# A change to a kernel

A Trainium2 kernel in Tile. Each change is traced through the code before it is run; then its result is given, and at the end why.

## The inputs

From the reference program:

~~~python
D_MODEL = 1024
BATCH = 1
SEQ = 512
DEPTH = 1
SB_HEADS = 16
SB_HEAD_DIM = 64
SB_WIDTH = SB_HEADS * SB_HEAD_DIM
RET_HEADS = 4
RET_QK_DIM = 256
RET_V_DIM = 2 * RET_QK_DIM
RET_QK_WIDTH = RET_HEADS * RET_QK_DIM
RET_V_WIDTH = RET_HEADS * RET_V_DIM
N_BRANCH = 2
BLOCK = 128
D_FF = -(-8 * D_MODEL // (3 * 256)) * 256
ROPE_BASE = 10000.0
EPS = 1e-6
N_MOD = 6
IN_SPLITS = (SB_WIDTH, 2 * SB_WIDTH, 3 * SB_WIDTH,
             3 * SB_WIDTH + RET_QK_WIDTH,
             3 * SB_WIDTH + 2 * RET_QK_WIDTH,
             3 * SB_WIDTH + 2 * RET_QK_WIDTH + RET_V_WIDTH,
             3 * SB_WIDTH + 2 * RET_QK_WIDTH + 2 * RET_V_WIDTH)
IN_WIDTH = 3 * SB_WIDTH + 2 * RET_QK_WIDTH + 2 * RET_V_WIDTH + N_BRANCH * D_MODEL
kernel_name = 'hybrid_stickbreaking_retention_block'
_drawn_inputs = setup_inputs
def setup_inputs(seed: int = 0) -> dict:
    key = jax.random.key(seed)
    ks = jax.random.split(key, 14)
    def nrm(k, shape, fan_in):
        return jax.random.normal(k, shape, jnp.float32) * (fan_in ** -0.5)
    x = jax.random.normal(ks[0], (BATCH, SEQ, D_MODEL), jnp.float32)
    c = jax.random.normal(ks[1], (BATCH, D_MODEL), jnp.float32)
    w_ada = nrm(ks[2], (DEPTH, D_MODEL, N_MOD * D_MODEL), D_MODEL)
    b_ada = 0.02 * jax.random.normal(ks[3], (DEPTH, N_MOD * D_MODEL), jnp.float32)
    g_norm1 = 1.0 + 0.02 * jax.random.normal(ks[4], (DEPTH, D_MODEL), jnp.float32)
    w_in = nrm(ks[5], (DEPTH, D_MODEL, IN_WIDTH), D_MODEL)
    b_branch = 0.02 * jax.random.normal(ks[6], (DEPTH, N_BRANCH * D_MODEL), jnp.float32)
    w_proj_sb = nrm(ks[7], (DEPTH, SB_WIDTH, D_MODEL), SB_WIDTH)
    w_proj_ret = nrm(ks[8], (DEPTH, RET_V_WIDTH, D_MODEL), RET_V_WIDTH)
    w_out = nrm(ks[9], (DEPTH, D_MODEL, D_MODEL), D_MODEL)
    g_norm2 = 1.0 + 0.02 * jax.random.normal(ks[10], (DEPTH, D_MODEL), jnp.float32)
    w_ffn_in = nrm(ks[11], (DEPTH, D_MODEL, 2 * D_FF), D_MODEL)
    w_ffn_out = nrm(ks[12], (DEPTH, D_FF, D_MODEL), D_FF)
    g_final = 1.0 + 0.02 * jax.random.normal(ks[13], (D_MODEL,), jnp.float32)
    return {'x': x, 'c': c, 'w_ada': w_ada, 'b_ada': b_ada, 'g_norm1': g_norm1,
            'w_in': w_in, 'b_branch': b_branch, 'w_proj_sb': w_proj_sb,
            'w_proj_ret': w_proj_ret, 'w_out': w_out, 'g_norm2': g_norm2,
            'w_ffn_in': w_ffn_in, 'w_ffn_out': w_ffn_out, 'g_final': g_final}
def setup_inputs(seed=0):
    import zlib
    import numpy as np
    out = dict(_drawn_inputs(seed))
    spreads = {}
    factors = {'g_norm1': 4.474, 'b_branch': 8.0, 'g_norm2': 4.448, 'g_final': 2.784}
    for name, (base, spread) in spreads.items():
        noise = np.random.default_rng([zlib.crc32(name.encode()), seed]).standard_normal(out[name].shape)
        drawn = base * np.exp(spread * noise) if base else spread * noise
        out[name] = jnp.asarray(drawn.astype(out[name].dtype))
    for name, factor in factors.items():
        out[name] = (out[name] * factor).astype(out[name].dtype)
    return out
~~~

## The kernel

This version passes the check below. Parts that the changes do not touch are left out, as marked.

~~~python
from contextlib import ExitStack
import numpy as np
import concourse.bacc as _bacc
import concourse.bass as bass
import concourse.tile as tile
from concourse import mybir
from concourse._compat import with_exitstack
from concourse.bass_utils import run_bass_kernel_spmd
F32 = mybir.dt.float32
F32R = mybir.dt.float32r
I32 = mybir.dt.int32
AF = mybir.ActivationFunctionType
ALU = mybir.AluOpType
PSUM = bass.MemoryType.PSUM
DRAM = bass.MemoryType.DRAM
P = 128
D = 1024
S = 512
KT = D // P
SBH = 16
HD = 64
RH = 4
RK = 256
RV = 512
DFF = 2816
NF = DFF // P
EPS = 1e-6
WCOLS = 1024
C_Q, C_K, C_V = 0, 1024, 2048
C_RQ, C_RK, C_RV, C_RG, C_BR = 3072, 4096, 5120, 7168, 9216
PE_SHIFT = (0,)
FF_CHUNKS = ((0, 1), (1, 2), (3, 2), (5, 2), (7, 2), (9, 2))
def weight_plan():
    plan = []
    def add(key, src, r0, nk, cols):
        plan.append((key, src, r0, nk, cols))
    def rng(a, n):
        return [(a, n)]
# ... lines 39 to 76 left out
BUFS = dict(raw=3, araw=2, whi=4, wlo=4, h=8, q=8, v=4, s=8, qp=2, o=8, t=7, ps=4, z=3, av=1, sm=12)
PLAN = weight_plan()
WIDX = {e[0]: n for n, e in enumerate(PLAN)}
ADA = (
# ... lines 81 to 86 left out
GEO = ((0, 0, 0, 512), (1, 0, 128, 384), (2, 0, 256, 256), (2, 256, 384, 128))
SEG = ((0, 1, 384, 896), (1, 2, 0, 0), (2, 1, 0, 512), (3, 0, 0, 0))
TGEO = ((0, 0), (1, 0), (2, 0), (1, 384))
TBANKW = (512, 512, 256)
# ... lines 91 to 100 left out
):
    nc = tc.nc
    cpool = ctx.enter_context(tc.tile_pool(name="cpool", bufs=1))
    wpool = ctx.enter_context(tc.tile_pool(name="wpool", bufs=1))
    apool = ctx.enter_context(tc.tile_pool(name="apool", bufs=1))
    pspool = ctx.enter_context(tc.tile_pool(name="pspool", bufs=8, space=PSUM))
    dpool = ctx.enter_context(tc.tile_pool(name="dpool", bufs=1, space=DRAM))
    uid = [0]
    def nm(s):
        uid[0] += 1
        return f"{s}_{uid[0]}"
    def ps():
        return pspool.tile([P, S], F32, tag="ps", bufs=BUFS["ps"], name=nm("ps"))
    def psa():
        return pspool.tile([P, S], F32, tag="av", bufs=BUFS["av"], name=nm("av"))
    def psz():
        return pspool.tile([P, S], F32, tag="z", bufs=BUFS["z"], name=nm("z"))
    def pair(tag):
        return apool.tile([P, 2, S], F32R, tag=tag, bufs=BUFS[tag], name=nm(tag))
    def tmp():
        return apool.tile([P, S], F32, tag="t", bufs=BUFS["t"], name=nm("t"))
    def otile():
        return apool.tile([P, S], F32, tag="o", bufs=BUFS["o"], name=nm("o"))
    def small(n, dt=F32):
        return cpool.tile([P, n], dt, tag=f"sm{n}{dt}", bufs=BUFS["sm"], name=nm("sm"))
    def f(ap):
        return ap.bitcast(F32)
    NCON = P + 48
    con = cpool.tile([P, NCON], F32, name="con")
    def table(src):
        t = wpool.tile([P, WCOLS], F32, tag="wlo", bufs=BUFS["wlo"], name=nm("table"))
        nc.sync.dma_start(t[:, : src.shape[1]], src)
        return t
    sm = cpool.tile([P, SM_N], F32, name="sm")
    cact = wpool.tile([P, D], F32, tag="whi", bufs=BUFS["whi"], name="cact")
    nc.sync.dma_start(sm, smalls)
    xpairs = [apool.tile([P, 2 * S], F32, tag="q", bufs=BUFS["q"], name=nm("x")) for _ in range(KT // 2)]
# ... lines 138 to 144 left out
    ones = cpool.tile([P, P], F32, name="ones")
    nc.vector.memset(ones, 1.0)
    eps = cpool.tile([P, 1], F32, name="eps")
    nc.vector.memset(eps, EPS)
    shifts = cpool.tile([P, KT], F32, name="shifts")
# ... lines 150 to 152 left out
    mod = cpool.tile([P, 48], F32, name="mod")
    ccol, g1b = mod[:, 0:KT], mod[:, KT : 2 * KT]
    negones = cpool.tile([P, P], F32R, name="negones")
    nc.vector.tensor_scalar_mul(negones, ones, -1.0)
    def load_raw(src, n, tag="raw"):
        raw = wpool.tile([P, WCOLS], F32, tag=tag, bufs=BUFS[tag], name=nm(tag))
        nc.sync.dma_start(raw[:, :n], src[:, :n])
        return raw
    def split(dst_hi, dst_lo, src, scale=1.0, eng=None):
        nc.scalar.activation(dst_hi, src, AF.Copy, scale=scale)
        if isinstance(scale, float) and scale == 1.0:
            return (eng or nc.vector).tensor_sub(dst_lo, src, f(dst_hi))
        return nc.vector.scalar_tensor_tensor(
            dst_lo, src, scale, f(dst_hi), op0=ALU.mult, op1=ALU.subtract
        )
    last_low = [None]
    due = []
    def weight(key, adding=False):
        idx = WIDX[key]
        _, _, _, nk, cols = PLAN[idx]
        nc_cols = sum(n for _, n in cols)
        n = nk * nc_cols
        raw = load_raw(wp[idx], n)
        hi = wpool.tile([P, WCOLS], F32R, tag="whi", bufs=BUFS["whi"], name=nm("whi"))
        lo = wpool.tile([P, WCOLS], F32R, tag="wlo", bufs=BUFS["wlo"], name=nm("wlo"))
        if adding:
            nc.scalar.activation(hi[:, :n], raw[:, :n], AF.Copy)
            low_dma(wp[idx][:, :n], hi[:, :n], lo[:, :n])
        else:
            last_low[0] = split(hi[:, :n], lo[:, :n], raw[:, :n])
        v = lambda t: t[:, :n].rearrange("p (k c) -> p k c", k=nk)
        return v(hi), v(lo)
    def mm(o, lhs, rhs, start, stop):
        return nc.tensor.matmul(o, lhs, rhs, start=start, stop=stop, skip_group_check=True).ins
    def mm3(o, lh, ll, rh, rl, start, stop):
        mm(o, lh, rh, start, False)
        mm(o, lh, rl, False, False)
        mm(o, ll, rh, False, stop)
    def gemm(o, w, acts, start=True, stop=True, t0=0, t1=S, ks=None):
        hi, lo = w
        n = len(acts)
        for k in ks or range(n):
            a = acts[k]
            ah, al = a if isinstance(a, tuple) else (a[:, 0, :], a[:, 1, :])
            mm3(o, hi[:, k, :], lo[:, k, :], ah[:, t0:t1], al[:, t0:t1],
                start and k == 0, stop and k == n - 1)
            if k == 2 and due:
                due.pop()()
    def ada_raw(n, tag):
        raws = []
        for half in range(2):
            raw = (apool if tag == "s" else wpool).tile([P, D], F32, tag=tag, bufs=BUFS[tag], name=nm(tag))
            nc.sync.dma_start(raw, wada[2 * n + half])
            raws.append(raw)
        return raws
    def ada(n, raws):
        pair_cols = []
        for raw, c in zip(raws, ADA[n]):
            col = small(1)
            nc.vector.scalar_tensor_tensor(
                raw, raw, 1.0, cact, op0=ALU.mult, op1=ALU.mult, accum_out=col
            )
            nc.vector.tensor_add(mod[:, c : c + 1], col, sm[:, SM_BADA + c : SM_BADA + c + 1])
            pair_cols.append(mod[:, c : c + 1])
        return pair_cols
    def gain(scale, g):
        a = small(1)
        nc.vector.scalar_tensor_tensor(a, scale, 1.0, g, op0=ALU.add, op1=ALU.mult)
        return a
    def sumsq(x, acc, eng=None):
        sq = tmp()[:, : x.shape[-1]]
        nc.scalar.activation(sq, x, AF.Square)
        if acc is None:
            return sq
        (eng or nc.vector).tensor_add(acc, acc, sq)
        return acc
    def colsum(o, sq, first=True, last=True):
        for b in range(4):
            mm(o[:, b : b + 1], sq[:, b * P : (b + 1) * P], ones[:, 0:1],
               first and b == 0, last and b == 3)
# ... lines 233 to 250 left out
    def rsqrt_act(v):
        y, t, w = (small(4)[:, : v.shape[-1]] for _ in range(3))
        nc.scalar.activation(w, v, AF.Ln)
        nc.scalar.activation(y, w, AF.Exp, scale=-0.5)
        nc.vector.scalar_tensor_tensor(t, y, -0.5, y, op0=ALU.mult, op1=ALU.mult)
        nc.vector.tensor_mul(t, t, v)
        nc.vector.scalar_tensor_tensor(y, t, 1.5, y, op0=ALU.add, op1=ALU.mult)
        return y, 1.0
    HALVES = (slice(0, 256), slice(256, 512))
    def rsqrt_rows(o, out):
        both = tmp()
        y, t = both[:, 0:256], both[:, 256:512]
        nc.scalar.activation(t, o, AF.Ln, scale=1.0 / D, bias=eps)
        nc.scalar.activation(y, t, AF.Exp, scale=-0.5)
        nc.vector.scalar_tensor_tensor(t, y, -0.5 / D, y, op0=ALU.mult, op1=ALU.mult)
        nc.vector.scalar_tensor_tensor(t, o, D * EPS, t, op0=ALU.add, op1=ALU.mult)
        nc.vector.scalar_tensor_tensor(out, t, 1.5, y, op0=ALU.add, op1=ALU.mult)
    def sigmoid_tables():
        return tc.keep_in_program_order(nc.scalar.preload_act_table_set("sigmoid_and_others"))
    def ln_exp_tables():
        return tc.keep_in_program_order(
            nc.scalar.preload_act_table_set("natural_log_exp_and_others")
        )
    last_diag = [None]
    def bcast(yc, o=None):
        y, cst = yc
        o = o or psz()
        for b in range(4):
            dg = cpool.tile([P, P], F32, tag="diag", bufs=3, name=nm("diag"))
            last_diag[0] = nc.vector.tensor_scalar(
                dg, ident, y[:, b : b + 1], cst, op0=ALU.mult, op1=ALU.mult
            )
            mm(o[:, b * P : (b + 1) * P], ones, dg, b == 0, b == 3)
        return o
    def rms(o, n):
        v = small(4)
        nc.vector.tensor_scalar(v, o[:, 0:4], 1.0 / n, EPS, op0=ALU.mult, op1=ALU.add)
        return rsqrt_act(v)
    def modulated(x, r, a, sh):
        xn = tmp()
        nc.vector.tensor_mul(xn, x, r)
        nc.scalar.activation(xn, xn, AF.Identity, bias=sh, scale=a)
        h = pair("h")
        split(h[:, 0, :], h[:, 1, :], xn)
        return h
    def ada_load(n):
        res = {}
        for half in (1, 0) if n == 0 else (0, 1):
            raw = apool.tile([P, D], F32, tag="s", bufs=BUFS["s"], name=nm("sraw"))
            nc.sync.dma_start(raw, wada[2 * n + half])
            res[half] = raw
        return res
    def start_weight(kt):
        raw = load_raw(wp[WIDX[("start", kt)]], WCOLS)
        hi = wpool.tile([P, WCOLS], F32R, tag="whi", bufs=BUFS["whi"], name=nm("whi"))
        lo = wpool.tile([P, WCOLS], F32R, tag="wlo", bufs=BUFS["wlo"], name=nm("wlo"))
        return raw, hi, lo
# ... lines 308 to 311 left out
    nc.sync.dma_start(con[:, P:], consts[:, P:NCON])
    cols_, mods, ts, hs = {}, {}, {}, []
    def dot(n, half):
        col = small(1)
        raw = raws[n][half]
        nc.vector.scalar_tensor_tensor(
            raw, raw, 1.0, cact, op0=ALU.mult, op1=ALU.mult, accum_out=col
        )
        cols_[n, half] = col
    def dot_pe(n):
        o = ps()
        for k in range(KT):
            mm(o[:, 0:64], raws[n][0][:, k * P : (k + 1) * P], ccol[:, k : k + 1].to_broadcast([P, 64]),
               k == 0, k == KT - 1)
        cols_[n, 0] = o[:, 0:1]
    def mod_shift(n):
        sh = shifts[:, n : n + 1] if n else small(1)
        b = SM_BADA + n
        nc.scalar.activation(sh, cols_[n, 0], AF.Identity, bias=sm[:, b : b + 1])
        mods[n, 0] = sh
    def mod_gain(n):
        a = small(1)
        nc.scalar.activation(a, cols_[n, 1], AF.Identity, bias=g1b[:, n : n + 1],
                             scale=sm[:, SM_G1 + n : SM_G1 + n + 1])
        mods[n, 1] = a
    def w_hi(n):
        raw, hi, _ = wts[n]
        nc.scalar.activation(hi, raw, AF.Copy)
    def w_lo(n):
        raw, hi, lo = wts[n]
        nc.vector.tensor_sub(lo, raw, f(hi))
    ALL = slice(0, S)
    def h_t(n, hv=ALL):
        if n == len(ts):
            ts[n] = otile()
        nc.vector.scalar_tensor_tensor(ts[n][:, hv], xts[n][:, hv], mods[n, 1], r1[:, hv],
                                       op0=ALU.mult, op1=ALU.mult)
    def h_hi(n, hv=ALL):
        if n == len(hs):
            hs.append(pair("h"))
        nc.scalar.activation(hs[n][:, 0, hv], ts[n][:, hv], AF.Identity, bias=mods[n, 0])
    def h_lo(n):
        nc.vector.scalar_tensor_tensor(
            hs[n][:, 1, :], ts[n], mods[n, 0], f(hs[n][:, 0, :]), op0=ALU.add, op1=ALU.subtract
        )
    with tc.manual_schedule(engines={nc.vector.engine, nc.scalar.engine, nc.tensor.engine}):
        nc.scalar.preload_act_table_set("natural_log_exp_and_others")
        busy = ps()
        def keep_busy(n, busy=busy):
            for _ in range(n):
                mm(busy, negones, negones[:, 0:1].to_broadcast([P, S]), True, True)
# ... lines 363 to 377 left out
        sq = {}
        for j in range(KT):
# ... lines 380 to 386 left out
            if j == 1:
                nc.vector.tensor_copy(cact[:, 0:S], cb[0])
            elif j == 6:
                nc.scalar.activation(cact[:, S:], cb[1], AF.Copy)
        s0, s1 = (psz()[:, 0:256] for _ in range(2))
        h0, h1 = HALVES
        def column_sums(o, hv, js):
            for j in js:
                mm(o, ones, sq[j][:, hv], j == 5, j == 7)
# ... lines 396 to 410 left out
        nc.scalar.activation(ts[0][:, h1], ts[0][:, h1], AF.Identity, bias=mods[0, 0])
        hs.append(pair("h"))
        w_hi(1)
        qk_ps = [ps() for _ in range(3)] + [psa()]
        v_ps = [ps()] + [psz() for _ in range(3)]
        def qk_products(w, act, hv, start=False, stop=False, banks=range(4)):
            for i in banks:
                mm(qk_ps[i][:, hv], w[:, i * P : (i + 1) * P], act[:, hv], start, stop)
        def v_products(act, w, blocks, start=False, stop=False):
            for b in blocks:
                mm(v_ps[b], act[:, b * P : (b + 1) * P], w[:, 512:], start, stop)
        for kt in range(KT):
# ... lines 423 to 427 left out
                dot(nx, 0)
            if kt:
                h_lo(kt)
            raw, hi, lo = wts[kt]
            ah, al = hs[kt][:, 0, :], hs[kt][:, 1, :]
            z = kt == KT - 1
            if kt == 0:
                for n, hv in enumerate(HALVES):
                    qk_products(raw, ts[0], hv, n == 0)
                    v_products(ts[0], raw, (2 * n, 2 * n + 1), True)
            elif z:
                for b in range(4):
                    v_products(ah, hi, (b,))
                    v_products(ah, lo, (b,))
                    v_products(al, hi, (b,), False, True)
                for i in range(4):
                    qk_products(hi, ah, ALL, banks=(i,))
                    qk_products(lo, ah, ALL, banks=(i,))
                    qk_products(hi, al, ALL, False, True, banks=(i,))
            else:
                qk_products(hi, ah, ALL)
                qk_products(lo, ah, ALL)
                if nx + 1 in PE_SHIFT:
                    dot_pe(nx + 1)
                v_products(ah, hi, range(4))
                v_products(ah, lo, range(4))
                qk_products(hi, al, ALL, False, z)
                v_products(al, hi, range(4), False, z)
            if kt == 5:
                nc.scalar.activation(hs[0][:, 0, :], ts[0], AF.Copy)
            elif z:
                nc.vector.tensor_sub(hs[0][:, 1, :], ts[0], f(hs[0][:, 0, :]))
            if nx < KT:
                dot(nx, 1)
                mod_shift(nx)
                mod_gain(nx)
                h_t(nx)
                h_hi(nx)
                w_lo(nx)
            if nx + 1 < KT:
                w_hi(nx + 1)
    rope = table(consts[:, NCON : NCON + 2 * S])
    cosT, sinT = rope[:, 0:S], rope[:, S : 2 * S]
    o_sb = [None] * 8
    sbq, sbk, sbv = {}, {}, {}
    def sb_qk_store(p, qp, kp):
        qhl, khl = pair("qp"), pair("qp")
        split(qhl[:, 0, :], qhl[:, 1, :], qp, 0.125)
        split(khl[:, 0, :], khl[:, 1, :], kp)
        kt_ = pair("q")
        for hf in range(2):
            r = slice(hf * HD, hf * HD + HD)
            qt = pair("q")
            nc.sync.dma_start(f(qt[0:HD]), f(qhl[r]))
            nc.sync.dma_start(f(qt[HD:P]), f(qhl[r]))
            nc.sync.dma_start(f(kt_[0:HD, hf, :]), f(khl[r, 0, :]))
            nc.sync.dma_start(f(kt_[HD:P, hf, :]), f(khl[r, 1, :]))
            sbq[2 * p + hf] = qt
            sbk[2 * p + hf] = kt_[:, hf, :]
    def sb_qk(p):
        qp, kp = ps(), ps()
        gemm(qp, weight(("sq", p)), hs)
        gemm(kp, weight(("sk", p)), hs)
        low = last_low[0]
        sb_qk_store(p, qp, kp)
        return low
    def causal(t, c):
        ap = t[:, :, c : c + P]
        nc.gpsimd.affine_select(
            ap, ap, pattern=[[0, 2], [1, P]], compare_op=ALU.is_ge, fill=0.0, base=0, channel_multiplier=-1
        )
    def sticks():
        sets = []
        for _ in range(2):
            big, rest = [raw_quarter("s") for _ in range(2)], tmp()
            for t in big:
                nc.gpsimd.memset(t[:, 511:1024:512], 0.0)
                nc.gpsimd.memset(t[:, 895:896], 0.0)
            nc.gpsimd.memset(rest[:, 255:512:256], 0.0)
            sets.append((big[0], rest[:, 0:256], big[1], rest[:, 256:512]))
        return sets
    def sb_front(h):
        q, k = sbq[h], sbk[h]
        z = [psz(), psz(), psz()]
        for i, bank, c, _ in reversed(SEG):
            w = (i + 1) * P
            for n in range(2):
                head_pe[h] = mm(z[bank][:, c : c + w], q[:, n, i * P : (i + 1) * P], k[:, 0:w],
                                n == 0 and c == 0, n == 1)
        n4, n1, b4, b1 = stick_sets[h % 2]
        for segs in ((3,), (2, 0), (1,)):
            for (t4, t1), scale in (((n4, n1), -1.0), ((b4, b1), 1.0)):
                for i, bank, c, at in (SEG[i] for i in segs):
                    w = (i + 1) * P - 1
                    t = t1 if i == 1 else t4
                    nc.scalar.activation(t[:, at : at + w], z[bank][:, c : c + w], AF.Sigmoid, scale=scale)
        return n4, n1, b4, b1
    def sb_scan(n4, n1, b4, b1):
        for n, b, d in ((n4, b4, diag), (n1, b1, diag[:, 640:896])):
            w = n.shape[-1]
            nc.vector.tensor_tensor_scan(n[:, ::-1], n[:, ::-1], d[:, ::-1], 0.0, op0=ALU.mult, op1=ALU.max)
            nc.vector.tensor_mul(b[:, 0 : w - 1], b[:, 0 : w - 1], n[:, 1:w])
    def sb_turn(n4, n1, b4, b1):
        at = [ps(), ps(), psa()]
        for i, _, _, a in reversed(SEG):
            t = b1 if i == 1 else b4
            for j in range(i + 1):
                bank, c = TGEO[j]
                c += (i - j) * P
                nc.tensor.transpose(at[bank][:, c : c + P], t[:, a + j * P : a + (j + 1) * P], ident)
        avs = {}
        for bank in (1,0,2):
            w = TBANKW[bank]
            avs[bank] = hl = pair("s")
            ins = split(hl[:, 0, :w], hl[:, 1, :w], at[bank][:, :w])
        return avs, ins
    def sb_out(h, avs):
# ... lines 545 to 559 left out
    def sb_sums():
        while late_sums:
            dst, own, u, u2 = late_sums.pop()
            nc.vector.tensor_add(dst[own], u[own], u2[own])
    head_pe = {}
    def rotary(p1, p2):
        res = []
        for c1, c2, op in ((cosT, sinT, ALU.subtract), (sinT, cosT, ALU.add)):
            m1, m2 = tmp(), tmp()
            nc.vector.tensor_mul(m1, p1, c1)
            nc.vector.tensor_mul(m2, p2, c2)
            nc.vector.tensor_tensor(m1, m1, m2, op=op)
            hl = pair("q")
            split(hl[:, 0, :], hl[:, 1, :], m1)
            res.append(hl)
        return res
    def tok_proj_wide(banks, ws):
        for part, key in enumerate(ws):
            hi, lo = weight(key)
            for k in range(2):
                h = hs[2 * part + k]
                a, z = part == 0 and k == 0, part == 3 and k == 1
                for b in range(4):
                    c = slice(b * P, (b + 1) * P)
                    mm(banks[b], h[:, 0, c], hi[:, k, :], a, False)
                    mm(banks[b], h[:, 0, c], lo[:, k, :], False, False)
                    mm(banks[b], h[:, 1, c], hi[:, k, :], False, z)
    def ret_v(banks):
        vt = [pair("v") for _ in range(4)]
        for t, o in zip(vt, banks):
            split(t[:, 0, :], t[:, 1, :], o)
        return vt
    def ret_scores(h, qk):
# ... lines 593 to 601 left out
        for j in (3, 2, 1, 0):
            bank, c, t0, w = GEO[j]
            if bank not in st:
                st[bank] = pair("s")
            hl = st[bank]
            split(hl[:, 0, c : c + w], hl[:, 1, c : c + w], z[bank][:, c : c + w],
                  gk[:, h * 4 + j : h * 4 + j + 1])
        for bank, c, _, _ in reversed(GEO):
            causal(st[bank], c)
        return st
    def ret_scale(h, ssq):
        v = small(4)
        nc.vector.tensor_mul(v, ssq, gq2[:, h * 4 : h * 4 + 4])
        nc.vector.tensor_scalar(v, v, 1.0, EPS, op0=ALU.mult, op1=ALU.add)
        y, cst = rsqrt(v)
        nc.vector.scalar_tensor_tensor(y, y, cst, gq[:, h * 4 : h * 4 + 4], op0=ALU.mult, op1=ALU.mult)
        return y
# ... lines 619 to 631 left out
    def ret_silu(h):
        banks = [ps() for _ in range(4)]
        tok_proj_wide(banks, [("rg", h, part) for part in range(4)])
        sgs = []
        for o in banks:
            sg = tmp()
            nc.scalar.activation(sg, o, AF.Silu)
            sgs.append(sg)
        return sgs
    def ret_gate(h, banks, y, sgs, between=lambda: None):
        for b, (o, sg) in enumerate(zip(banks, sgs)):
            nc.vector.scalar_tensor_tensor(sg, o, y[:, b : b + 1], sg, op0=ALU.mult, op1=ALU.mult)
        ys = []
        for e, o in enumerate((psz(), psz(), psz(), psa())):
            for b, sg in enumerate(sgs):
                nc.tensor.transpose(o[:, b * P : (b + 1) * P], sg[:, e * P : (e + 1) * P], ident)
            hl = pair("s")
            ins = split(hl[:, 0, :], hl[:, 1, :], o)
            ys.append(hl)
            between()
        return ys
    spill = dpool.tile([8, P, S], F32, name="spill")
    gspill = dpool.tile([8, P, S], F32, name="gspill")
    vspill = dpool.tile([8, P, 2, S], F32, name="vspill")
    def ret_proj(h, ys, before=lambda i: None):
        for i in range(4):
            before(i)
            hi, lo = weight(("pr", h, i))
            for c in range(2):
                o = ps()
                gemm(o, (hi[:, :, c * P : (c + 1) * P], lo[:, :, c * P : (c + 1) * P]), ys)
                t = otile()
                nc.scalar.activation(t, o, AF.Copy)
# ... lines 665 to 668 left out
    def gate(i):
        o = ps()
        gemm(o, weight(("br", i), True), hs)
        two = wpool.tile([P, WCOLS], F32, tag="araw", bufs=BUFS["araw"], name=nm("g"))
        g = two[:, :S]
        nc.scalar.activation(g, o, AF.Sigmoid, bias=sm[:, SM_BB + i : SM_BB + i + 1])
        return g, two[:, S:]
    def ret_mix(d):
        g, r = gate(8 + d)
        nc.sync.dma_start(r, spill[d])
        late_mixes.append((d, g, r))
    late_mixes = []
    def ret_mixed():
        while late_mixes:
            d, g, r = late_mixes.pop()
            nc.vector.tensor_mul(g, g, r)
            nc.sync.dma_start(spill[d], g)
    gains2 = []
    later = list(range(8, 24))
    def ada_early(tag="araw"):
        n = later.pop(0)
        return n, ada_raw(n, tag)
    def ada_after(ins, loaded=None):
        with tc.issue_after(ins.ins):
            n, raws = loaded or ada_early()
            sh, sc = ada(n, raws)
            if 12 <= n < 20:
                j = n - 12
                gains2.append((gain(sc, sm[:, SM_G2 + j : SM_G2 + j + 1]), sh))
    def quarter(tag):
        return pair(tag).rearrange("p a b -> p (a b)")
    def tiles(t):
        return t.rearrange("p (k c) -> p k c", k=4)
    def raw_quarter(tag):
        return apool.tile([P, 2 * S], F32, tag=tag, bufs=BUFS[tag], name=nm(tag))
    def wtile(tag):
        if tag in ("s", "h", "q", "v"):
            return quarter(tag)
        return wpool.tile([P, WCOLS], F32R, tag=tag, bufs=BUFS[tag], name=nm(tag))
    def low_dma(src, hi, lo):
        nc.scalar.activation(lo, f(hi), AF.Copy, scale=-1.0)
        nc.gpsimd.dma_start(lo, src.bitcast(F32R), accum_op=ALU.add)
        return hi, lo
    def split_dma(src, hi, lo):
        return low_dma(src, high(src, hi), lo)
    def high(t, hi):
        nc.scalar.activation(hi, t, AF.Copy)
        return hi
    def low(t, hi, lo):
        last_low[0] = nc.vector.tensor_sub(lo, t, f(hi))
        return hi, lo
    def sv_acts():
        def part_of(lo, kh, th):
            return [hs[4 * kh + k][:, lo, th * 256 : th * 256 + 256] for k in range(4)]
        acts = {}
        for key, kh, th in (("A11", 0, 0), ("A12", 1, 0), ("A22", 1, 1)):
            acts[key] = part_of(0, kh, th), part_of(1, kh, th)
        def part_h(kh, th):
            return [(ts[4 * kh + k][:, th * 256 : th * 256 + 256], shift(4 * kh + k)) for k in range(4)]
        def shift(n):
            return shifts[:, n : n + 1]
        def parts(t, tag):
            n = 2 if tag == "o" else 4
            his, los = [], []
            for k in range(0, 4, n):
                hi, lo = (
                    apool.tile([P, n * 256], F32R, tag=tag, bufs=BUFS[tag], name=nm(tag)) for _ in range(2)
# ... lines 736 to 742 left out
        def s_sum(dst, x, sc, y, op0, op1):
            for k in range(4):
                d = slice(k * 256, k * 256 + 256)
                u, v = (t[:, d] if hasattr(t, "shape") else t[k][0] for t in (x, y))
                nc.vector.scalar_tensor_tensor(dst[:, d], u, sc[k], v, op0=op0, op1=op1)
# ... lines 748 to 752 left out
        both = cpool.tile([P, 4], F32, name="both")
# ... lines 754 to 763 left out
        yield
        acts["S3"] = parts(s3, "qp")
        s_sum(t, a12, high_k, t, ALU.add, ALU.subtract)
        yield
        acts["S4"] = parts(t, "o")
        yield
    def sv_raw(name, half, c, piece, tag):
        if tag == "s":
            r = raw_quarter(tag)
        else:
            r = wpool.tile([P, WCOLS], F32, tag=tag, bufs=BUFS[tag], name=nm(tag))
        nc.sync.dma_start(r, wp[WIDX[name, half, c, piece]])
        return r
    def sv_parts(raw, dma=False, tags=("whi", "wlo")):
        hi, lo = wtile(tags[0]), wtile(tags[1])
        return split_dma(raw, hi, lo) if dma else low(raw, high(raw, hi), lo)
    def sv_product(key, pieces, banks=None):
        ah, al = sacts[key]
        first = banks is None
        banks = banks or [ps(), ps()]
        for n, (hi, lo) in enumerate(pieces):
            for k in range(2):
# ... lines 786 to 794 left out
    def sv_store(n, hc, srcs):
        for g in range(2):
            vt = vts[2 * hc + g, n] = pair("v" if hc == 0 else "s")
            for b in range(2):
                t4 = vt[:, b, :].rearrange("p (r s d) -> p r s d", r=2, s=4)
                src = srcs[b][:, g * 256 : g * 256 + 256].rearrange("p (r s d) -> p r s d", r=2, s=2)
                split(t4[:, :, 0:4:3, :], t4[:, :, 1:3, :], src)
            if hc:
                nc.sync.dma_start(vspill[2 * g + n], f(vt))
    rvts, rsgs = {}, {}
    def rv_store(n, hc, srcs):
        for b in range(2):
            if hc:
                sg = srcs[b]
                nc.scalar.activation(sg, sg, AF.Silu)
                rsgs[2 * n + b] = sg
            else:
                vt = rvts[2 * n + b] = pair("v")
                split(vt[:, 0, :], vt[:, 1, :], srcs[b])
    PI = range(2)
    def sub(a, b, out):
        for x, y, o in zip(a, b, out):
            nc.vector.tensor_sub(o, x, y)
    def seven(name, h, gate, store, scores=lambda: None, outs=lambda: None, first=False, early=3):
        w1, b11, b12, b22 = [], [], [], []
        def ahead(i):
            if i == 0 and not b11:
                b11.extend(sv_raw(name, 0, 0, n, "s") for n in PI)
                b12.extend(sv_raw(name, 0, 1, n, "araw") for n in PI)
            elif i == 1 and not w1:
                w1.extend(sv_parts(r, False, ("whi", "wlo") if first else "vv") for r in b11)
            elif i == 2:
                b22.extend(sv_raw(name, 1, 1, n, "s") for n in PI)
            elif i == 3 and not first:
                sub(b12, b11, b11)
        def copied(z, us):
            for t, o in zip(us, z):
                nc.scalar.activation(t, o, AF.Copy)
            return us
# ... lines 834 to 844 left out
        if not first:
            x = sv_product("A11", w1)
        z = copied(x, [ps() for _ in PI])
        w2 = [sv_parts(r) for r in b21]
        loaded = [ada_early("s") for _ in range(early)]
# ... lines 850 to 853 left out
        for two in loaded:
            ada_after(last_low[0], two)
        sv_product("S2", w6, z)
        u2 = copied(z, [tmp() for _ in PI])
# ... lines 858 to 873 left out
    def quarter_product(key, w, o, first=False):
        hi, lo = (tiles(t) for t in w)
        ah, al = sacts[key]
        for i in PI:
            c, oc = slice(i * P, i * P + P), o[:, i * 256 : i * 256 + 256]
            for k in range(4):
                mm3(oc, hi[:, k, c], lo[:, k, c], ah[k], al[k],
                    first and i == 0 and k == 0, i == 1 and k == 3)
    def quarters(key, between, late, biases=(None, None)):
        def load(half, c, tag):
            r = wpool.tile([P, WCOLS], F32, tag=tag, bufs=BUFS[tag], name=nm(tag))
            nc.sync.dma_start(r, wp[WIDX[(*key, half, c)]])
            return r
        def turned(t):
            return t.rearrange("p (f h c) -> p h f c", f=2, h=2)
        def as_two(o):
            return o.rearrange("p (f c) -> p f c", f=2)
        def take(out, o, bias):
            if bias is None:
                return nc.scalar.activation(out, as_two(o), AF.Copy)
            for f_ in PI:
                nc.scalar.activation(out[:, f_], as_two(o)[:, f_], AF.Identity, bias=bias[f_])
# ... lines 896 to 902 left out
        nc.vector.tensor_sub(b22, b22, b11)
        x, z, v = ps(), ps(), ps()
        quarter_product("A11", w1, x, True)
        nc.scalar.activation(z, x, AF.Copy)
# ... lines 907 to 933 left out
    def ret_qk(h, between):
        k, q = (rotary(t[:, 0:S], t[:, S:]) for t in quarters(("qk", h), between, h == 1))
        return q + k
    def early_gates(g):
        col = SM_BB + 4 * g
        biases = [[sm[:, col + 2 * c + f_ : col + 2 * c + f_ + 1] for f_ in PI] for c in PI]
        for c, t in zip((1, 0), quarters(("gates", g), lambda: None, False, biases)):
            d = 4 * g + 2 * c
            nc.sync.dma_start(gspill[d : d + 2].rearrange("k p c -> p k c"), t.rearrange("p (k c) -> p k c", k=2))
# ... lines 943 to 962 left out
    def last_gate():
        ys = ret_gate(3, *outs, sgs)
        table_load.append(sigmoid_tables())
        return ys
    seven("sv", 3, last_gate, sv_store, first=True, early=2)
    act_table = table_load[0]
    diag = table(consts[:, NCON + 2 * S :])
    stick_sets = sticks()
    def sb_v(g):
        sbv[g] = [pair("v") for _ in PI]
        for n, vt in enumerate(sbv[g]):
            nc.sync.dma_start(f(vt), vspill[2 * (g - 2) + n])
    sbv.update({g: [vts[g, n] for n in PI] for g in PI})
    mixes = [(ret_mix, d) for d in range(8)]
    def mix(n):
        for _ in range(n):
            fn, d = mixes.pop(0)
            fn(d)
    for p in PI:
        low_ = sb_qk(p)
        for _ in range(1):
            ada_after(low_)
    fronts = {}
    def heads(h):
        with tc.issue_after(act_table.ins):
            ins = act_table
            if h:
                if h % 8 == 1 and h > 8:
                    sb_v(2)
                    sb_v(3)
                avs, ins = sb_turn(*fronts.pop(h - 1))
            if h < 16:
                fronts[h] = sb_front(h)
                sb_scan(*fronts[h])
            with tc.issue_after(ins.ins):
                sb_sums()
                ret_mixed()
            if h:
                if h % 2:
                    o_sb[h // 2] = otile()
                due.append(lambda: sb_out(h - 1, avs))
    for h in range(17):
        heads(h)
        p = h // 2 + 2
        if p > 7:
            mix(1)
            if h == 16:
                ret_mixed()
            if h == 16:
                sb_sums()
        elif h in (5, 9, 11):
            mix(1)
        else:
            low_ = sb_qk(p)
            if h in (2, 4, 6):
                ada_after(low_)
    acts = []
    for j in range(8):
        hl = pair("q" if j < 4 else "s")
        split(hl[:, 0, :], hl[:, 1, :], o_sb[j])
        acts.append(hl)
    ms = []
    for d in range(8):
        o = ps()
        gemm(o, weight(("ps", d)), acts)
        r, t = tmp(), tmp()
        nc.sync.dma_start(r, spill[d])
        nc.sync.dma_start(t, gspill[d])
        nc.scalar.activation(t, t, AF.Sigmoid)
        nc.vector.tensor_mul(t, t, o)
        nc.vector.tensor_add(t, t, r)
        hl = pair("h")
        ins = split(hl[:, 0, :], hl[:, 1, :], t)
        ms.append(hl)
        if later:
            ada_after(ins)
    ln_exp_tables()
    def half_colsum(sq, half):
        o = psz()
        for b in range(2):
            c = half.start + b * P
            mm(o[:, b : b + 1], sq[:, c : c + P], ones[:, 0:1], b == 0, b == 1)
        return o
    def half_scale(o, then=lambda: None):
        v = small(4)[:, 0:2]
        nc.vector.tensor_scalar(v, o[:, 0:2], 1.0 / D, EPS, op0=ALU.mult, op1=ALU.add)
        then()
        y, cst = rsqrt_act(v)
        dgs = []
        for b in range(2):
            dg = cpool.tile([P, P], F32, tag="diag", bufs=3, name=nm("diag"))
            nc.vector.tensor_scalar(dg, ident, y[:, b : b + 1], cst, op0=ALU.mult, op1=ALU.mult)
            dgs.append(dg)
        return dgs
    def half_bcast(dgs):
        r = psz()
        for b in range(2):
            mm(r[:, b * P : (b + 1) * P], ones, dgs[b], b == 0, b == 1)
        return r[:, 0:256]
    def half_rms(sq, half):
        return half_bcast(half_scale(half_colsum(sq, half)))
    x1 = [None] * 8
    def residual(d, o, gcol, hv=slice(0, S)):
        return nc.vector.scalar_tensor_tensor(
            x1[d][:, hv], o[:, hv], mod[:, gcol + d : gcol + d + 1], x1[d][:, hv],
            op0=ALU.mult, op1=ALU.add,
        )
# ... lines 1070 to 1073 left out
    def parted(t):
        return t.rearrange("p (k h c) -> p k h c", k=2, h=2)
    def high7(key, src, tags):
        acts7[key] = two = [quarter(t) for t in tags]
        for n, t in enumerate(two):
            ins = nc.scalar.activation(
                parted(t)[:, :, 0, :], src[:, n * S : n * S + S].rearrange("p (k c) -> p k c", k=2), AF.Copy
            )
        return ins.ins
    def low7(key, src, halves=(0, 1)):
        for n in halves:
            t = parted(acts7[key][n])
            ins = nc.vector.tensor_sub(
                t[:, :, 1, :], src[:, n * S : n * S + S].rearrange("p (k c) -> p k c", k=2), f(t[:, :, 0, :])
            )
        return ins.ins
    def act7(key, k):
        t = acts7[key][k // 2]
        c = k % 2 * S
        return t[:, c : c + 256], t[:, c + 256 : c + S], t[:, c : c + S]
    WIDE, LOWD = 2, (2,)
    ready = {}
    raws_of, sums_of = {}, {}
    def load_ff(p, half, c, tag):
        if tag in ("h", "q"):
            r = raw_quarter(tag)
            nc.sync.dma_start(r, wp[WIDX["ff", p, half, c]])
            return r
        r = wpool.tile([P, WCOLS], F32, tag=tag, bufs=BUFS[tag], name=nm(tag))
        nc.sync.dma_start(r, wp[WIDX["ff", p, half, c]])
        return r
    SUM = {5: ((0, 1), (0, 0)), 6: ((1, 1), 5), 4: ((1, 0), 6), 7: ((1, 1), (0, 1))}
    def load_raws(p, quarters):
        raw = raws_of.setdefault(p, {})
        for q in quarters:
            if q not in raw:
                raw[q] = load_ff(p, *q, "araw" if q[1] else "raw")
    def sums(p, **tags):
        raw, t = raws_of[p], sums_of.setdefault(p, {})
        for key, tag in tags.items():
            n = int(key[1])
            a, b = SUM[n]
            t[n] = raw_quarter(tag)
            ins = nc.vector.tensor_sub(t[n], raw[a], t[b] if b in t else raw[b])
        return ins.ins
    def prepare(p, n, tags=None):
        if n < 3:
            load_raws(p, [(n - 1, 0)])
            hi, lo = (wtile(t) for t in tags or " sh"[n] * 2)
            raw = raws_of[p][n - 1, 0]
            w = (low(raw, high(raw, hi), lo) if p >= WIDE and n in LOWD else
                 low_dma(wp[WIDX["ff", p, n - 1, 0]], high(raw, hi), lo))
        elif n == 3:
            raw = raws_of[p][1, 1] if p >= WIDE else load_ff(p, 1, 1, "raw")
            w = low(raw, high(raw, wtile("whi")), wtile("wlo"))
        else:
            t = sums_of[p][n]
            w = low(t, high(t, wtile("whi")), wtile("wlo"))
        ready[p, n] = w
    def prepare_item(it):
# ... lines 1134 to 1139 left out
        if p > 1 and n == (5 if p >= WIDE else 6):
            sums(p, t5="s", t6="s")
        elif p > 1 and n == 7:
            sums(p, t7="h")
        elif n == 4 and 4 not in sums_of[p]:
            sums(p, t4="h")
        prepare(p, n)
        if p > 1 and n == 1:
            load_raws(p, [(0, 1), (1, 1)])
        elif n == 2 and 6 in sums_of.get(p, {}):
            sums(p, t4="h")
    SEVEN = {1: "A11", 2: "A12", 3: "S4", 4: "A22", 5: "S1", 6: "S2", 7: "S3"}
    part = {}
    def product(p, n, o, first, last, at=None, then=None, late=None):
# ... lines 1154 to 1177 left out
    def wide_product(p, n, banks, first, last):
        hi, lo = (tiles(t) for t in ready.pop((p, n)))
        for i, o in enumerate(banks):
            c = slice(i * P, (i + 1) * P)
            for k in range(4):
                mm(o, hi[:, k, c], act7(SEVEN[n], k)[2], first and k == 0, False)
        for i, o in enumerate(banks):
            c = slice(i * P, (i + 1) * P)
            for k in range(4):
                mm(o[:, 256:S], lo[:, k, c], act7(SEVEN[n], k)[0], False, last and k == 3)
    def both_sums(banks, t=None):
        t = t or tmp()
        for i, o in enumerate(banks):
            c = t[:, i * 256 : i * 256 + 256]
            nc.scalar.activation(c, o[:, 0:256], AF.Copy)
            nc.vector.tensor_add(c, c, o[:, 256:S])
        return t
    def both_added(t, banks, u=None):
        u = u or t
        for part_ in (0, 256):
            for i, o in enumerate(banks):
                c = slice(i * 256, i * 256 + 256)
                nc.vector.tensor_add(u[:, c], (t if part_ == 0 else u)[:, c], o[:, part_ : part_ + 256])
        return u
    def run_wide(p, n):
        d = part.setdefault(p, {})
        alone = "s0" in d
        if n == (6 if alone else 1):
            d["z"] = [ps(), ps()]
        elif n == 5:
            d["v"] = [ps(), ps()]
        elif n == 2:
            d["y"] = [psz(), psz()]
        banks = d["v" if n in (3, 5) else "y" if n == 2 else "z"]
        wide_product(p, n, banks, n in (1, 5, 2) or alone and n == 6, n in (2, 3, 4))
        added = (lambda b: both_added(d["p1"], b, tmp())) if alone else both_sums
        if n == 1:
            d["p1"] = both_sums(banks)
        elif n == 5:
            d["p5"] = both_sums(banks)
        elif n == 6:
            d["u2"] = added(banks)
        elif n == 2:
            s0 = both_added(d["p1"], banks)
            nc.scalar.activation(s0, s0, AF.Silu)
        elif n == 7:
            u3 = added(banks)
            nc.vector.tensor_add(d["p5"], d["p5"], u3)
        elif n == 3:
            both_added(d["u2"], banks)
            nc.vector.tensor_mul(d["u2"], d["u2"], d["s0" if alone else "p1"])
        elif n == 4:
            c21 = added(banks)
            nc.scalar.activation(c21, c21, AF.Silu)
            nc.vector.tensor_mul(c21, c21, d["p5"])
            store_act(p, d["u2"], c21)
    def store_act(p, *halves):
        tag = "h" if chunk_of[p] % 2 else "s"
        hi, lo = pair(tag), pair(tag)
        for hv, t in zip(HALVES, halves):
            split(hi[:, :, hv], lo[:, :, hv], t.rearrange("p (a b) -> p a b", a=2))
        ff_acts[chunk_of[p]] += [(hi[:, i, :], lo[:, i, :]) for i in range(2)]
        del part[p]
    def run_product(p, n):
        if p >= WIDE:
            return run_wide(p, n)
        d = part.setdefault(p, {})
        if n in (1, 4):
            d["xy"[n > 1]] = ps()
        elif n in (5, 6, 7):
            d[" vzw"[n - 4]] = psz()
        product(p, n, d[" xxvyvzw"[n]], n not in (2, 3), n not in (1, 5))
        take_out(p, n)
    def take_out(p, n):
        d = part[p]
        if n == 1:
            d["p1"] = tmp()
            nc.scalar.activation(d["p1"], d["x"], AF.Copy)
        elif n == 2:
            d["s0"] = tmp()
            nc.scalar.activation(d["s0"], d["x"], AF.Silu)
        elif n == 6:
            d["u2"] = tmp()
            nc.vector.tensor_add(d["u2"], d["z"], d["p1"])
        elif n == 5:
            d["c22"] = tmp()
            nc.scalar.activation(d["c22"], d["v"], AF.Copy)
        elif n == 7:
            d["u3"] = tmp()
            nc.vector.tensor_add(d["u3"], d["w"], d["u2"])
            nc.vector.tensor_add(d["c22"], d["c22"], d["u3"])
        elif n == 4:
            nc.vector.tensor_add(d["u3"], d["y"], d["u3"])
            nc.scalar.activation(d["u3"], d["u3"], AF.Silu)
        elif n == 3:
            nc.vector.tensor_add(d["u2"], d["v"], d["u2"])
            nc.vector.tensor_mul(d["u2"], d["u2"], d["s0"])
            nc.vector.tensor_mul(d["u3"], d["u3"], d["c22"])
            store_act(p, d["u2"], d["u3"])
    def out_weight(c, i):
        idx = WIDX["fo", c, i]
        nk = PLAN[idx][3]
        n = nk * 256
        raw = load_raw(wp[idx], n)[:, :n]
        hi, lo = wtile("whi")[:, :n], wtile("wlo")[:, :n]
        split(hi, lo, raw)
        return [
            tuple(t.rearrange("p (k c) -> p k c", k=nk)[:, :, j * P : (j + 1) * P] for t in (hi, lo))
            for j in range(2)
        ]
    def run_out(c, i, j):
        o = psa() if j else psz()
        gemm(o, ready["out", c, i].pop(0), ff_acts[c])
        residual(2 * i + j, o, 40)
    NP, NC, AHEAD = NF // 2, len(FF_CHUNKS), 4
    chunk_of = {p: c for c, (p0, n) in enumerate(FF_CHUNKS) for p in range(p0, p0 + n)}
    ff_acts = {c: [] for c in range(NC)}
    FIRST = [(0, 1), (0, 2), (1, 1), (0, 4), (1, 2), (0, 6), (0, 5), (0, 7)]
# ... lines 1296 to 1316 left out
    for d in range(4):
        o = ps()
        gemm(o, weight(("wo", d)), ms)
        res = residual(d, o, 16)
        sq = tmp() if d else None
# ... lines 1322 to 1326 left out
        with tc.issue_after(last_sq.ins), tc.issue_after(res.ins):
            if d == 0:
                prepare(0, 1, "qq")
                sums(0, t5="s", t6="s", t4="s", t7="s")
            elif d == 1:
                prepare(0, 2, "qq")
                t0 = sums_of[0]
                ready[0, 4] = low(t0[4], high(t0[4], wtile("s")), wtile("s"))
            elif d == 2:
                prepare(1, 1, "qq")
                ready[0, 6] = low(t0[6], high(t0[6], wtile("s")), wtile("s"))
    tail = range(4, 8)
    banks = {d: ps() for d in tail}
    wts = {d: weight(("wo", d)) for d in tail}
    h0, h1 = HALVES
    with tc.manual_schedule(engines={nc.vector.engine, nc.scalar.engine, nc.tensor.engine}):
        def wo(d, hv, ks):
            gemm(banks[d][:, hv], wts[d], ms, t0=hv.start, t1=hv.stop, ks=ks)
        def square(d, hv):
            sq = tmp()[:, 0:256]
            nc.scalar.activation(sq, x1[d][:, hv], AF.Square)
            return sq
        def add_square(sq, hv):
            nc.vector.tensor_add(acc[:, hv], acc[:, hv], sq)
        def scaled(m, kh, ks, hv, r):
            for k in ks:
                a, sh = gains2[4 * kh + k]
                xn = m[:, k * 256 : (k + 1) * 256]
                nc.vector.tensor_mul(xn, x1[4 * kh + k][:, hv], r)
                nc.scalar.activation(xn, xn, AF.Identity, bias=sh, scale=a)
# ... lines 1357 to 1395 left out
        b_hi = high(first, wtile("whi"))
# ... lines 1397 to 1402 left out
        k5 = high(t0[5], wtile("whi"))
# ... lines 1404 to 1465 left out
        k6 = high(t1[6], wtile("whi"))
# ... lines 1467 to 1471 left out
        held = sums(1, t4="h")
    def after_opening():
        hold = ExitStack()
        for ins in (held, held_act, held_pe):
            hold.enter_context(tc.issue_after(ins))
        return hold
# ... lines 1478 to 1495 left out
    FULL, LAST = range(3), range(3, 8)
# ... lines 1497 to 1504 left out
    with tc.manual_schedule(engines={nc.vector.engine, nc.scalar.engine, nc.tensor.engine}):
        banks = {d: ps() if d < 7 else psa() for d in LAST}
        def out_half(d, hv, ks=None):
            gemm(banks[d][:, hv], wts[d], acts, t0=hv.start, t1=hv.stop, ks=ks)
        def out_sq(d, hv):
            sq = tmp()[:, 0:256]
            nc.scalar.activation(sq, x1[d][:, hv], AF.Square)
            return sq
        r = tmp()
        gfh = cpool.tile([P, P], F32, tag="diag", bufs=3, name=nm("gfh"))[:, 0:8]
        nc.vector.tensor_scalar(gfh, sm[:, SM_GF : SM_GF + 8], -0.5 / D, None, op0=ALU.mult)
        def roots(o, out, t, e):
            nc.scalar.activation(t, o, AF.Ln, scale=1.0 / D, bias=eps)
            nc.scalar.activation(t, t, AF.Exp, scale=-0.5)
            nc.vector.tensor_mul(e, t, t)
            nc.vector.scalar_tensor_tensor(e, o, D * EPS, e, op0=ALU.add, op1=ALU.mult)
            nc.vector.scalar_tensor_tensor(out, e, -3.0 * D, t, op0=ALU.add, op1=ALU.mult)
        fin = {
            (hv.start, half): wpool.tile([P, WCOLS], F32, tag=tag, bufs=BUFS[tag], name=nm("fin"))
# ... lines 1524 to 1526 left out
        def gained(d, hv):
            piece = fin[hv.start, d // 4][:, d % 4 * 256 : d % 4 * 256 + 256]
            nc.scalar.activation(piece, x1[d][:, hv], AF.Copy, scale=gfh[:, d : d + 1])
        def norm(d):
            two = fin[0, d // 4][:, d % 4 * 256 : (d % 4 + 2) * 256].rearrange("p (k t) -> p k t", k=2)
            nc.vector.tensor_mul(two, two, r[:, h0].unsqueeze(1).to_broadcast([P, 2, 256]))
            nc.sync.dma_start(columns[d * P : (d + 2) * P, :].rearrange("(k p) t -> p k t", k=2), two)
        def row_sums(o, sq, first=False, last=False):
            for b in range(2):
                mm(o[:, b : b + 1], sq[:, b * P : (b + 1) * P], ones[:, 0:1], first and b == 0, last and b == 1)
        def turned_round(half, b, ks):
            for k in ks:
                nc.tensor.transpose(
                    rows[half, b][:, k * P : (k + 1) * P],
                    fin[256, half][:, k * 256 + b * P : k * 256 + b * P + P], ident,
                )
# ... lines 1543 to 1545 left out
        def out_h1(d):
            residual(d, banks[d], 40, h1)
            sqs[d] = out_sq(d, h1)
# ... lines 1549 to 1648 left out
def kernel(**inputs):
# ... lines 1650 to 1652 left out
    aps = [nc.dram_tensor(n, a.shape, mybir.dt.from_np(a.dtype), kind="ExternalInput").ap()
           for n, a in ins.items()]
    o = nc.dram_tensor("out_0_dram", (D, S), F32, kind="ExternalOutput").ap()
# ... lines 1656 to 1663 left out
~~~

## The check

Each version is built for the chip and then run in the instruction-level simulator with its race detector on. The run must end, and the outputs must be finite and agree with the reference within bounds. A version can fail by a data race, a semaphore race, a deadlock, NaN or inf, wrong values, a read of memory that it has not written, or a refusal by the build. The simulator fills memory that was never written with NaN and refuses most reads of bytes that still belong to an earlier tile. Tile gives a tile its slot at its first write; tiles of one tag take their slots in the order in which the code first writes them, while other ready work may be reordered; a deadlock over slots is found when the kernel is built.

## Change 1, to the kernel above

~~~diff
--- before.py
+++ after.py
@@ -470,9 +470,8 @@
     cosT, sinT = rope[:, 0:S], rope[:, S : 2 * S]
     o_sb = [None] * 8
     sbq, sbk, sbv = {}, {}, {}
-    def sb_qk_store(p, qp, kp):
-        qhl, khl = pair("qp"), pair("qp")
-        split(qhl[:, 0, :], qhl[:, 1, :], qp, 0.125)
+    def sb_qk_store(p, qhl, kp):
+        khl = pair("qp")
         split(khl[:, 0, :], khl[:, 1, :], kp)
         kt_ = pair("q")
         for hf in range(2):
@@ -484,13 +483,20 @@
             nc.sync.dma_start(f(kt_[HD:P, hf, :]), f(khl[r, 1, :]))
             sbq[2 * p + hf] = qt
             sbk[2 * p + hf] = kt_[:, hf, :]
+    def sb_q(p):
+        o = ps()
+        gemm(o, weight(("sq", p)), hs)
+        hl = pair("qp")
+        split(hl[:, 0, :], hl[:, 1, :], o, 0.125)
+        return hl
+    def sb_k(p, qhl):
+        o = ps()
+        gemm(o, weight(("sk", p)), hs)
+        low = last_low[0]
+        sb_qk_store(p, qhl, o)
+        return low
     def sb_qk(p):
-        qp, kp = ps(), ps()
-        gemm(qp, weight(("sq", p)), hs)
-        gemm(kp, weight(("sk", p)), hs)
-        low = last_low[0]
-        sb_qk_store(p, qp, kp)
-        return low
+        return sb_k(p, sb_q(p))
     def causal(t, c):
         ap = t[:, :, c : c + P]
         nc.gpsimd.affine_select(
@@ -1010,12 +1016,13 @@
                 ret_mixed()
             if h == 16:
                 sb_sums()
-        elif h in (5, 9, 11):
-            mix(1)
+        elif h % 2:
+            low_ = sb_k(p, qp)
+            if h in (1, 3, 5):
+                ada_after(low_)
+            mix(h in (7, 9, 11))
         else:
-            low_ = sb_qk(p)
-            if h in (2, 4, 6):
-                ada_after(low_)
+            qp = sb_q(p)
     acts = []
     for j in range(8):
         hl = pair("q" if j < 4 else "s")
~~~

### Trace

**Step 1. The diff, hunk by hunk.**
- Hunk 1: `sb_qk_store(p, qhl, kp)` takes the finished q pair. Its `pair("qp")` for q and its q split move out; the k split and the eight DMAs stay (tags `qp` bufs 2, `q` bufs 8).
- Hunk 2: new `sb_q(p)` (one `ps`, weight `("sq", p)`, one `qp` pair) and `sb_k(p, qhl)` (one `ps`, weight `("sk", p)`, `last_low`, the store). `sb_qk` becomes `sb_k(p, sb_q(p))`.
- Hunk 3: in the head loop, even h below 12 runs `qp = sb_q(p)`. Odd h runs `sb_k(p, qp)`, `ada_after` at 1, 3, 5 and `mix(h in (7, 9, 11))`.

**Step 2. Which p does each trip handle?**
`p = h // 2 + 2` gives 2, 2, 3, 3, 4, 4, 5, 5, 6, 6, 7, 7 for h = 0 to 11, and 8 or more from h = 12. An even h and the odd h after it share p, so `qp` always belongs to the pair `sb_k` finishes.
The old loop called `sb_qk` at h = 0, 1, 2, 3, 4, 6, 7, 8, 10, which computed pairs 2, 3 and 5 twice. The second copies rewrote the same `sbq`/`sbk` entries from the same weights and `hs`, so dropping them changes no value.

**Step 3. Are q and k written before a head reads them?**
`sb_front(h)` reads `sbq[h], sbk[h]`. Heads 0 to 3 come from `for p in PI`. Pair 2 (heads 4, 5) is stored at h = 1 and first read in `heads(4)`. Pair 4 (heads 8, 9) is stored at h = 5 and read at h = 8. Pair 7 (heads 14, 15) is stored at h = 11 and read at h = 14. Every store in the loop precedes its first read by at least two trips.
Both halves of each destination get a DMA: `qt[0:HD]` and `qt[HD:P]` for all of `qhl[r]`, then `kt_` for each `hf`. Nothing is left unwritten.

**Step 4. Does the q split keep its operands and scale?**
`split(hl[:, 0, :], hl[:, 1, :], o, 0.125)` is the old call under new names. ScalarE copies from PSUM with a scale; VectorE runs `scalar_tensor_tensor` with one PSUM tensor (`src`) and one SBUF tensor (`f(dst_hi)`). The Trainium skill's PSUM page allows at most one PSUM tensor input for a VectorE instruction, and this has one. The outputs are 4-byte SBUF values. The operands are legal.

**Step 5. Can the two `qp` slots deadlock now that q is held across a trip?**
At h = 0 the q pair takes one slot and lives until its DMAs at h = 1. At h = 1 `khl` takes the other slot. At h = 2 the next q pair needs a slot: the readers of pair 2's `qhl` and `khl` are all traced at h = 1, so the release does not depend on anything later. Between an even and an odd trip, `heads(h)` allocates no printed `qp` tile; `sb_out`'s body is left out. An earlier printed user is `acts["S3"] = parts(s3, "qp")`; the preliminary `sb_qk(0)` and `sb_qk(1)` already pass through the same two slots before the loop. At most one pair of q and one of k is live, and the printed allocations form no cycle.

**Step 6. The `q` slots, eight of them.**
Each store first writes in the order `qt`(even head), `kt_`, `qt`(odd head). Pairs 0 and 1 take 6. At h = 1, pair 2 needs 3: slots 7 and 8 are free, and the third comes from head 0's `qt`, last read in `heads(0)`. At h = 3, pair 3 can use pair 0's other two slots (read last in `heads(1)`) and those of pair 1, whose last reader is `heads(3)`, traced just before. At h = 11, pair 7 follows `heads(11)`, so pair 5 is finished. Live pairs after a store stay near two, or 6 slots. Demand falls from the old loop, which stored three extra triples.

**Step 7. PSUM tag `ps` and the bank hazards.**
Old `sb_qk` held two `ps` tiles through two products; now each is split soon after its product. `sb_turn` takes two `ps` and one `av`, all read by its splits in the same call. Tile orders each matmul group against the ScalarE and VectorE reads of its bank. The group in `gemm` starts with `start and k == 0` on its own whole-bank tile, so no other group's accumulation bits are cleared.

**Step 8. Does `due` still drain once per trip, and with the right head?**
`heads(h)` for h > 0 appends `lambda: sb_out(h - 1, avs)`, bound to that call's locals. Even trips have the `sb_q` gemm, odd trips the `sb_k` gemm, and h = 12 to 16 the `gate` gemm; each pops it at `k == 2`. At h = 7, 9, 11 `sb_k` pops it and the mix finds `due` empty. So h = 1 runs `sb_out(0)`, h = 8 runs `sb_out(7)`, and h = 16 runs `sb_out(15)`. `sb_v(2)` and `sb_v(3)` in `heads(9)` therefore still follow `sb_out(7)`. The three `s` pairs in `avs` are consumed in the same trip as before; beside four stick tiles they make 7 of 8.

**Step 9. Mix count and `araw`.**
`range(True)` is one trip and `range(False)` none. Mixes run at 7, 9, 11 and at 12 to 16: 3 + 5 = 8, matching `for d in range(8)`, with no pop from an empty list. The gate's `araw` tile is held until `ret_mixed`, called in the next `heads` or at the end of h = 16. Ada loads take two `araw` slots at 1, 3, 5, before the first mix at 7, so a mix in the loop never holds a slot while an ada asks for two. `spill[d]` reads and writes keep their order.

**Step 10. Ada count and `last_low`.**
The calls at 1, 3, 5 replace those at 2, 4, 6, three each, so `later` is popped equally often and `gains2` keeps its order. `cact`, which occupies a `whi` slot, keeps its last use in the `ps` loop. In `sb_k`, `low = last_low[0]` follows `weight(("sk", p))`, whose non-adding path sets it to a VectorE subtraction. That instruction is earlier in the trace than the ada work hung behind it, so the NoSync edge points forward.

**Step 11. Names.**
`sb_qk_store` has one printed caller left, `sb_k`, with the new argument. `qp` is assigned at h = 0 before h = 1 reads it. The body of `sb_out` is left out; nothing printed connects it to the moved calls beyond `due`.

**Step 12. Forecast.**
No place followed above leads to a fault. The riskiest new access is the DMA read of `qhl` one trip after its write, across a whole `heads(h)`. It is closed by `qhl` staying one of two `qp` slots until the DMAs in `sb_qk_store`, which Tile orders after both split halves. The change is expected to build, run and match the reference; the residual risk lies in slot pressure inside left-out lines.

Verdict before the run: it passes the check (chance of passing: 90 in 100).

### Result

The version passed the check.

## Why change 1 passed

A near version deadlocked:

~~~text
DeadlockException: Deadlock detected!
Tile s_861_4791 (needed by I-4792, InstActivation from kernel.py::162) is waiting for a slot of tag 's' of pool 'apool' (bufs=8); all of that tag's slots are held by s_789_4429, s_790_4430, s_792_4437, s_793_4438, s_850_4742, s_851_4745, s_852_4748, s_860_4788.
Tile av_871_4837 (needed by I-4838, InstMatmult from kernel.py::186) is waiting for a slot of tag 'av' of pool 'pspool' (bufs=1); all of that tag's slots are held by av_859_4777.
Tile z_939_5168 (needed by I-5172, InstMatmult from kernel.py::186) is waiting for a slot of tag 'z' of pool 'pspool' (bufs=3); all of that tag's slots are held by z_906_5007, z_907_5008, z_938_5167.
[cut]
~~~

From that version to this one:

~~~diff
--- before.py
+++ after.py
@@ -471,7 +471,6 @@
     o_sb = [None] * 8
     sbq, sbk, sbv = {}, {}, {}
-    def sb_qk_store(p, qp, kp):
-        qhl, khl = pair("qp"), pair("qp")
-        split(qhl[:, 0, :], qhl[:, 1, :], qp, 0.125)
+    def sb_qk_store(p, qhl, kp):
+        khl = pair("qp")
         split(khl[:, 0, :], khl[:, 1, :], kp)
         kt_ = pair("q")
@@ -485,11 +484,18 @@
             sbq[2 * p + hf] = qt
             sbk[2 * p + hf] = kt_[:, hf, :]
+    def sb_q(p):
+        o = ps()
+        gemm(o, weight(("sq", p)), hs)
+        hl = pair("qp")
+        split(hl[:, 0, :], hl[:, 1, :], o, 0.125)
+        return hl
+    def sb_k(p, qhl):
+        o = ps()
+        gemm(o, weight(("sk", p)), hs)
+        low = last_low[0]
+        sb_qk_store(p, qhl, o)
+        return low
     def sb_qk(p):
-        qp, kp = ps(), ps()
-        gemm(qp, weight(("sq", p)), hs)
-        gemm(kp, weight(("sk", p)), hs)
-        low = last_low[0]
-        sb_qk_store(p, qp, kp)
-        return low
+        return sb_k(p, sb_q(p))
     def causal(t, c):
         ap = t[:, :, c : c + P]
@@ -1012,9 +1018,10 @@
                 sb_sums()
         elif h % 2:
-            mix(h in (5, 9, 11))
+            low_ = sb_k(p, qp)
+            if h in (1, 3, 5):
+                ada_after(low_)
+            mix(h in (7, 9, 11))
         else:
-            low_ = sb_qk(p)
-            if h in (2, 4, 6):
-                ada_after(low_)
+            qp = sb_q(p)
     acts = []
     for j in range(8):
~~~

The delicate point is the deferred output. `heads(h)` ends with `due.append(lambda: sb_out(h - 1, avs))`, and only `gemm`, at `if k == 2 and due`, runs it. So a trip needs a `gemm` after its `heads(h)`, or the three `s` pairs of `avs` stay held. In the loop's odd trips below 12 the new line `low_ = sb_k(p, qp)` supplies one, through `gemm(o, weight(("sk", p)), hs)`; even trips have `sb_q`.

The near version ran `mix(h in (5, 9, 11))` on odd trips, so h = 1, 3 and 7 had no `gemm`. At h = 1, `sb_out(0)` stays queued. `heads(2)` then runs `sb_turn` for head 1, with four stick tiles and three pairs held: 4 + 3 = 7, so its first pair takes slot 8 and its second waits. The message has that shape: eight holders of `s` (four s_789 to s_793, then s_850, s_851, s_852, then s_860), with s_861 waiting on an InstActivation, like `split`'s first write. Matching those ids to sticks, head 0 and head 1 is likely; the message does not name them. The held av_859 fits this `sb_turn`'s own `psa()`, whose split needs a pair after s_861; the wait on `av` is then likely part of the cycle, since a queued `sb_out` that needs that slot cannot run, and the wait on `z` is likely a consequence. The rule comes from code and message: a slot frees only after its readers, and those readers were traced later and likely need the `av` slot that is held behind this wait.

On a chip. No chip run of this version is shown, and a pass in the simulator leaves that open.

The trace in hindsight. The forecast was right. Step 8 decided it: it checked that each trip pops `due`, and counted three pairs beside four stick tiles, "7 of 8", which recounts correctly. Step 12 instead named the `qhl` read as the riskiest access; the near run points to the `due` drain.

Recounted: old calls at nine trips, pairs 2, 3 and 5 twice; mixes 3 + 5 = 8; three ada calls on each side; `q` demand of three per pair.

Steps 5, 8 and 11 rested on `sb_out`, whose body is left out. The pass settles the doubts about slots of `qp`, `q` and `s` in this build.

To carry over. When a change moves products between loop trips and deferred work runs only inside a product, check for every trip that a product follows the append. Otherwise count the slots that the queued work still holds when the next trip allocates.
